# A change to a kernel

A Trainium2 kernel in Tile. Each change is traced through the code before it is run; then its result is given, and at the end why.

## The inputs

From the reference program:

~~~python
D_MODEL = 1024
BATCH = 1
SEQ = 256
DEPTH = 2
CTX_LEN = 256
GRID_W = 64
EPS = 1e-6
N_HEADS = 8
HEAD_DIM = 64
V_DIM = 2 * HEAD_DIM
Q_WIDTH = N_HEADS * 2 * HEAD_DIM
K_WIDTH = N_HEADS * 2 * HEAD_DIM
V_WIDTH = N_HEADS * V_DIM
ATTN_WIDTH = V_WIDTH
Q_BLOCK = 128
ROPE_THETA = 10000.0
AXIS_DIM = HEAD_DIM // 2
ROPE_PAIRS = AXIS_DIM // 2
POOL_WINDOWS = (2, 4, 8, 16)
POOL_GROUPS = len(POOL_WINDOWS)
POOL_WIDTH = 512
POOL_GROUP_DIM = POOL_WIDTH // POOL_GROUPS
N_BRANCHES = 2
OFF_POOL = 0
OFF_Q = OFF_POOL + POOL_WIDTH
OFF_K = OFF_Q + Q_WIDTH
OFF_V = OFF_K + K_WIDTH
OFF_G = OFF_V + V_WIDTH
IN_WIDTH = OFF_G + N_BRANCHES * D_MODEL
D_FF = 2752
N_EXPERTS = 8
TOP_K = 2
D_FF_EXPERT = 1408
N_DENSE = (DEPTH + 1) // 2
N_MOE = DEPTH // 2
kernel_name = "hybrid_pool_diffattn_moe_dit"
_drawn_inputs = setup_inputs
def setup_inputs(seed: int = 0) -> dict:
    key = jax.random.key(seed)
    ks = iter(jax.random.split(key, 32))
    def nrm(shape, scale):
        return jax.random.normal(next(ks), shape, jnp.float32) * scale
    D = D_MODEL
    return {
        "x": nrm((BATCH, SEQ, D), 1.0),
        "c": nrm((BATCH, D), 1.0),
        "ctx": nrm((BATCH, CTX_LEN, D), 1.0),
        "c_ctx": nrm((D,), 1.0),
        "w_mod": nrm((DEPTH, D, 6 * D), 0.5 * D ** -0.5),
        "b_mod": nrm((DEPTH, 6 * D), 0.02),
        "norm1_g": 1.0 + nrm((DEPTH, D), 0.02),
        "norm2_g": 1.0 + nrm((DEPTH, D), 0.02),
        "w_in": nrm((DEPTH, D, IN_WIDTH), D ** -0.5),
        "pool_w": nrm((DEPTH, POOL_GROUPS, POOL_GROUP_DIM, POOL_GROUP_DIM), POOL_GROUP_DIM ** -0.5),
        "pool_scale": 1.0 + nrm((DEPTH, POOL_WIDTH), 0.1),
        "lam_q1": nrm((DEPTH, HEAD_DIM), 0.1),
        "lam_k1": nrm((DEPTH, HEAD_DIM), 0.1),
        "lam_q2": nrm((DEPTH, HEAD_DIM), 0.1),
        "lam_k2": nrm((DEPTH, HEAD_DIM), 0.1),
        "subln_g": 1.0 + nrm((DEPTH, V_DIM), 0.02),
        "w_pool_proj": nrm((DEPTH, POOL_WIDTH, D), POOL_WIDTH ** -0.5),
        "w_attn_proj": nrm((DEPTH, ATTN_WIDTH, D), ATTN_WIDTH ** -0.5),
        "w_out": nrm((DEPTH, D, D), D ** -0.5),
        "ffn_w1": nrm((N_DENSE, D, D_FF), D ** -0.5),
        "ffn_w3": nrm((N_DENSE, D, D_FF), D ** -0.5),
        "ffn_w2": nrm((N_DENSE, D_FF, D), D_FF ** -0.5),
        "router_w": nrm((N_MOE, D, N_EXPERTS), D ** -0.5),
        "moe_w1": nrm((N_MOE, N_EXPERTS, D, D_FF_EXPERT), D ** -0.5),
        "moe_w3": nrm((N_MOE, N_EXPERTS, D, D_FF_EXPERT), D ** -0.5),
        "moe_w2": nrm((N_MOE, N_EXPERTS, D_FF_EXPERT, D), D_FF_EXPERT ** -0.5),
        "final_g": 1.0 + nrm((D,), 0.02),
    }
def setup_inputs(seed=0):
    import zlib
    import numpy as np
    out = dict(_drawn_inputs(seed))
    spreads = {}
    factors = {'norm1_g': 5.57,
     'norm2_g': 3.097,
     'lam_q1': 5.113,
     'lam_k1': 5.009,
     'lam_q2': 5.644,
     'lam_k2': 5.085,
     'subln_g': 7.727,
     'final_g': 2.796}
    for name, (base, spread) in spreads.items():
        noise = np.random.default_rng([zlib.crc32(name.encode()), seed]).standard_normal(out[name].shape)
        drawn = base * np.exp(spread * noise) if base else spread * noise
        out[name] = __import__('jax').numpy.asarray(drawn.astype(out[name].dtype))
    for name, factor in factors.items():
        out[name] = (out[name] * factor).astype(out[name].dtype)
    return out
~~~

## The kernel

This version passes the check below. Parts that the changes do not touch are left out, as marked.

~~~python
import math
from contextlib import ExitStack
import numpy as np
import concourse.bass as bass
import concourse.tile as tile
from concourse import mybir
F32 = mybir.dt.float32
F32R = mybir.dt.float32r
I32 = mybir.dt.int32
BF = mybir.dt.bfloat16
AF = mybir.ActivationFunctionType
OP = mybir.AluOpType
AX = mybir.AxisListType
PSUM = bass.MemoryType.PSUM
D, T, NT, KD = 1024, 256, 512, 8
NH, HD, PW, GRID = 8, 64, 512, 64
DFF, NE, DFE = 2752, 8, 1408
EPS = 1e-6
WINDOWS = (2, 4, 8, 16)
FF_GROUPS = ((0, 6), (6, 12), (12, 18), (18, 22))
MOE_COLS = ((0, 512), (512, 512), (1024, 384))
MOD_PE = (0, 2)
SHUF = [(j + 16) % 32 for j in range(32)]
C_BMOD, C_G1, C_G2, C_PS, C_SUB, C_LAM, C_L = 0, 48, 56, 64, 68, 69, 73
C_FIN, C_EPS, C_N = 2 * C_L, 2 * C_L + 8, 2 * C_L + 9
K_COS, K_SIN, K_ID, K_TRI, K_INV, K_IOTA, K_LT, K_N = 0, 256, 512, 640, 768, 1792, 2048, 2112
def lam_init(l):
    return 0.8 - 0.6 * math.exp(-0.3 * l)
# ... lines 29 to 48 left out
class Stream:
    def __init__(self):
        self.parts, self.at, self.n = [], {}, 0
    def add(self, key, a):
        if a is not None:
            self.parts.append(np.ascontiguousarray(a, dtype=a.dtype).reshape(128, -1))
            n = self.parts[-1].shape[1]
            self.at[key] = (self.n, n)
            self.n += 128 * n
    def flat(self):
        return np.concatenate([p.ravel() for p in self.parts])
def blk(w):
    return w.reshape(-1, 128, w.shape[1]).transpose(1, 0, 2)
def lay_out(i):
    s = Stream()
    wm = i["w_mod"][0][:, :2 * D].reshape(D, 2, 4, 256).transpose(0, 2, 1, 3).reshape(D, 4, 512)
    for g in MOD_PE:
        for kh in (0, 4):
            s.add(("mod0", g, kh), blk(wm[:, g])[:, kh:kh + 4])
    for l in range(2):
        wm = i["w_mod"][l].T.reshape(6, KD, 128, D)
        for c in range(6):
            for k in range(KD):
                if l or c > 1 or k // 2 not in MOD_PE:
                    s.add(("mod", l, c, k), wm[c, k])
        w = i["w_in"][l]
        u, q, kk, v, g = np.split(w, [512, 1536, 2560, 3584], axis=1)
        for j in range(0, 4, 2):
            s.add(("u", l, j), np.stack([blk(u[:, (j + a) * 128:(j + a + 1) * 128]) for a in (0, 1)], 1))
        for h in range(NH):
            c = slice(h * 128, (h + 1) * 128)
            s.add(("qk", l, h), np.stack([blk(q[:, c]), blk(kk[:, c])], 1))
        for h in range(0, NH, 2):
            s.add(("v", l, h), blk(v[:, h * 128:(h + 2) * 128]))
        for j in range(KD):
            c = slice(j * 128, (j + 1) * 128)
            s.add(("g", l, j), np.stack([blk(g[:, :D][:, c]), blk(g[:, D:][:, c])], 1))
        for j in range(KD):
            c = slice(j * 128, (j + 1) * 128)
            s.add(("ap", l, j), np.concatenate([blk(i["w_attn_proj"][l][:, c]), blk(i["w_pool_proj"][l][:, c])], 1))
        for j in range(0, KD, 2):
            ww = i["w_out"][l]
            s.add(("o", l, j), np.stack([blk(ww[:, (j + a) * 128:(j + a + 1) * 128]) for a in (0, 1)], 1))
        s.add(("pw", l), i["pool_w"][l].transpose(1, 0, 2))
    w1, w3, w2 = i["ffn_w1"][0], i["ffn_w3"][0], i["ffn_w2"][0]
    for f in range(21):
        c = slice(f * 128, (f + 1) * 128)
        s.add(("f13", f), np.stack([blk(w1[:, c]), blk(w3[:, c])], 1))
    s.add(("f13", 21), blk(np.concatenate([w1[:, 2688:], w3[:, 2688:]], 1)))
    w2p = blk(np.concatenate([w2, np.zeros((64, D), np.float32)], 0))
    for a, b in FF_GROUPS:
        x = w2p[:, a:b].reshape(128, b - a, KD, 128).transpose(0, 2, 1, 3).reshape(128, KD * (b - a), 128)
        for c in range(0, x.shape[1], 16):
            s.add(("f2", a, c), x[:, c:c + 16])
    for e in range(NE):
        for nm, ww in (("m1", i["moe_w1"][0, e]), ("m3", i["moe_w3"][0, e])):
            b = blk(ww)
            for c0, cn in MOE_COLS:
                for kh in (0, 4):
                    s.add((nm, e, c0, kh), b[:, kh:kh + 4, c0:c0 + cn])
        b = blk(i["moe_w2"][0, e])
        for f in range(0, 11, 2):
            s.add(("m2", e, f), b[:, f:f + 2])
    return s
def vectors(i):
    v = np.zeros((128, C_N), np.float32)
    for l in range(2):
        o = l * C_L
        v[:, o + C_BMOD:o + C_BMOD + 48] = i["b_mod"][l].reshape(48, 128).T
        v[:, o + C_G1:o + C_G1 + 8] = i["norm1_g"][l].reshape(8, 128).T
        v[:, o + C_G2:o + C_G2 + 8] = i["norm2_g"][l].reshape(8, 128).T
        v[:, o + C_PS:o + C_PS + 4] = i["pool_scale"][l].reshape(4, 128).T
        v[:, o + C_SUB] = i["subln_g"][l]
        for j, n in enumerate(("lam_q1", "lam_q2", "lam_k1", "lam_k2")):
            v[:64, o + C_LAM + j] = i[n][l]
    v[:, C_FIN:C_FIN + 8] = i["final_g"].reshape(8, 128).T
    v[:, C_EPS] = EPS
    return v
class Kern:
    def __init__(self, tc, st, ins, out, at):
        self.tc, self.nc, self.st, self.ins, self.out, self.at = tc, tc.nc, st, ins, out, at
        self.n = 0
    def name(self, s):
        self.n += 1
        return f"{s}_{self.n}"
    def t(self, pool, shape, dt=F32, tag=None, bufs=None):
        return pool.tile(shape, dt, name=self.name(tag), tag=tag, bufs=bufs)
    def setup(self, mods):
        nc, tc, st = self.nc, self.tc, self.st
        self.cp = st.enter_context(tc.tile_pool(name="consts", bufs=1))
        self.wp = st.enter_context(tc.tile_pool(name="weights", bufs=1))
        self.pg = st.enter_context(tc.tile_pool(name="pages", bufs=1))
        self.np = st.enter_context(tc.tile_pool(name="norm", bufs=1))
        self.ps = st.enter_context(tc.tile_pool(name="psum", bufs=1, space=PSUM))
        self.mp = mods.enter_context(tc.tile_pool(name="mods", bufs=1))
        cp = self.cp
        self.silc = cp.tile([128, KD, 2], F32, name="silc")
        nc.sync.dma_start(self.silc, self.ins["cc"])
        self.vec = cp.tile([128, C_N], F32, name="vec")
        nc.sync.dma_start(self.vec, self.ins["vec"])
        nc.scalar.activation(self.silc, self.silc, AF.Silu)
        self.sil = self.mp.tile([128, 2, D], F32, name="sil")
        for j, n in enumerate(("c", "c_ctx")):
            a = self.ins[n]
            nc.gpsimd.dma_start(self.sil[:, j], bass.AP(tensor=a.tensor, offset=a.offset, ap=[[0, 128], [1, D]]))
        nc.scalar.activation(self.sil, self.sil, AF.Silu)
        self.ident = cp.tile([128, 128], F32, name="ident")
        nc.gpsimd.dma_start(self.ident, self.ins["cst"][:, K_ID:K_ID + 128])
        self.mod = [cp.tile([128, 6, KD, 2], F32, name=f"mod{l}") for l in range(2)]
        self.modA = cp.tile([128, 2, 2, KD, 2], F32, name="modA")
        self.lamc = cp.tile([128, 2, 4], F32, name="lamc")
    def late_consts(self):
        nc, cp = self.nc, self.cp
        self.rot = cp.tile([128, 512], F32, name="rot")
        nc.sync.dma_start(self.rot, self.ins["cst"][:, K_COS:K_COS + 512])
    def ones(self):
        nc, cp = self.nc, self.cp
        self.onesD = cp.tile([128, 128], F32, name="onesD")
        nc.vector.memset(self.onesD, 1.0 / D)
        self.onesH = cp.tile([128, 128], F32, name="onesH")
        nc.vector.memset(self.onesH, 1.0 / 128)
        self.ones1 = cp.tile([128, 128], F32, name="ones1")
        nc.vector.memset(self.ones1, 1.0)
    def col(self, l, c):
        return self.vec[:, l * C_L + c:l * C_L + c + 1]
    def bank(self, tag):
        return self.t(self.ps, [128, 512], F32, tag=tag, bufs={"mm": 3, "sc": 3, "tr": 1, "o": 1}[tag])
    def anybank(self):
        self.rr = (getattr(self, "rr", -1) + 1) % 8
        return self.bank(("mm", "sc", "mm", "sc", "tr", "mm", "sc", "o")[self.rr])
    def src(self, key):
        o, n = self.at[key]
        a = self.ins["wst"]
        return bass.AP(tensor=a.tensor, offset=a.offset + o, ap=[[n, 128], [1, n]]), n
    def rawtile(self, pool=None):
        self.nraw = getattr(self, "nraw", 0) + 1
        if pool and self.nraw % 4 == 0:
            return self.t(pool, [128, 2048], F32, tag="raw2", bufs=1)
        return self.t(self.wp, [128, 2048], F32, tag="raw", bufs=3)
    def wload(self, key, pool=None):
        nc = self.nc
        ap, n = self.src(key)
        raw = self.rawtile(pool)
        nc.sync.dma_start(raw[:, :n], ap)
        return self.split_w(raw, n)
    def split_w(self, raw, n, step=1024):
        nc, r = self.nc, []
        for c in range(0, n, step):
            m = min(step, n - c)
            hi = self.t(self.wp, [128, 1024], F32R, tag="whi", bufs=4)
            lo = self.t(self.wp, [128, 1024], F32R, tag="wlo", bufs=4)
            nc.scalar.copy(hi[:, :m], raw[:, c:c + m])
            nc.vector.tensor_sub(lo[:, :m], raw[:, c:c + m], hi[:, :m].bitcast(F32))
            r.append((hi, lo))
        return r
    def split(self, x, hi, lo):
        self.nc.scalar.copy(hi, x)
        return self.nc.vector.tensor_sub(lo, x, hi.bitcast(F32))
    def mm3(self, out, a, b, start, stop):
        mm = self.nc.tensor.matmul
        mm(out, a[0], b[0], start=start, stop=False)
        mm(out, a[0], b[1], start=False, stop=False)
        mm(out, a[1], b[0], start=False, stop=stop)
    @staticmethod
    def wb(halves, b, n=128):
        per = 1024 // n
        hi, lo = halves[b // per]
        s = slice((b % per) * n, (b % per + 1) * n)
        return hi[:, s], lo[:, s]
    def mod_tile(self, l, c, k, ctx=True):
        nc = self.nc
        ap, n = self.src(("mod", l, c, k))
        raw = self.t(self.mp, [128, D], F32, tag="mraw", bufs=2)
        nc.sync.dma_start(raw, ap)
        for s in range(2 if ctx else 1):
            junk = self.t(self.mp, [128, D], BF, tag="junk", bufs=1)
            nc.vector.scalar_tensor_tensor(junk, raw, 1.0, self.sil[:, s], op0=OP.mult, op1=OP.mult,
                                           accum_out=self.mod[l][:, c, k, s:s + 1])
        n = 2 if ctx else 1
        nc.vector.tensor_scalar_add(self.mod[l][:, c, k, :n], self.mod[l][:, c, k, :n],
                                    self.col(l, C_BMOD + c * 8 + k))
        if c in (1, 4):
            self.nc.vector.tensor_scalar(self.modA[:, l, c // 4, k, :n], self.mod[l][:, c, k, :n], 1.0,
                                         self.col(l, (C_G1, C_G2)[c // 4] + k), op0=OP.add, op1=OP.mult)
    def lam(self):
        nc = self.nc
        for l in range(2):
            p = self.t(self.cp, [128, 2], F32, tag="lamp", bufs=2)
            o = l * C_L + C_LAM
            nc.vector.tensor_mul(p, self.vec[:, o:o + 2], self.vec[:, o + 2:o + 4])
            b = self.bank("o")
            nc.tensor.matmul(b[:, :2], self.ones1, p, start=True, stop=True)
            e = self.t(self.cp, [128, 2], F32, tag="lame", bufs=2)
            nc.scalar.activation(e, b[:, :2], AF.Exp)
            nc.vector.tensor_sub(self.lamc[:, l, 0:1], e[:, 1:2], e[:, 0:1])
            nc.vector.tensor_scalar(self.lamc[:, l, 1:2], self.lamc[:, l, 0:1], -lam_init(l), None, op0=OP.add)
            nc.vector.tensor_scalar(self.lamc[:, l, 2:3], self.col(l, C_SUB), 1.0 - lam_init(l), None, op0=OP.mult)
    def mod_rows(self, g, kh, b=None):
        nc = self.nc
        b = b or self.bank("tr")
        ap, n = self.src(("mod0", g, kh))
        raw = self.rawtile()
        nc.sync.dma_start(raw, ap)
        for k in range(4):
            nc.tensor.matmul(b[:2], self.silc[:, kh + k], raw[:, k * 512:(k + 1) * 512],
                             start=kh + k == 0, stop=kh + k == KD - 1)
        return b
    def mod_cols(self, g, b):
        nc = self.nc
        row = self.t(self.np, [2, 512], F32, tag="row", bufs=1)
        nc.scalar.copy(row, b[:2])
        bt = self.bank("o")
        for j in range(4):
            nc.tensor.transpose(bt[:, 2 * j:2 * j + 2], row[:, j * 128:(j + 1) * 128], self.ident[:2, :2])
        k = 2 * g
        bv = bt[:, :8].rearrange("p (c k s) -> p c k s", c=2, k=2)
        for c in range(2):
            o = C_BMOD + c * 8 + k
            nc.vector.tensor_add(self.mod[0][:, c, k:k + 2], bv[:, c],
                                 self.vec[:, o:o + 2, None].to_broadcast([128, 2, 2]))
        nc.vector.scalar_tensor_tensor(self.modA[:, 0, 0, k:k + 2], self.mod[0][:, 1, k:k + 2], 1.0,
                                       self.vec[:, C_G1 + k:C_G1 + k + 2, None].to_broadcast([128, 2, 2]),
                                       op0=OP.add, op1=OP.mult)
    def tables(self):
        self.tc.keep_in_program_order(self.nc.scalar.preload_act_table_set("natural_log_exp_and_others"))
    def rstd(self, x):
        nc = self.nc
        acc = None
        b = self.bank("o")
        for k in range(KD):
            sq = self.t(self.np, [128, T], F32, tag="sq", bufs=2)
            nc.scalar.activation(sq, x[k], AF.Square)
            if k == 0:
                self.tables()
            if k == KD - 1:
                nc.tensor.matmul(b[:, :T], self.onesD, acc, start=True, stop=False)
                nc.tensor.matmul(b[:, :T], self.onesD, sq, start=False, stop=True)
            elif acc is None:
                acc = sq
            else:
                a2 = self.t(self.np, [128, T], F32, tag="acc", bufs=2)
                nc.vector.tensor_add(a2, acc, sq)
                acc = a2
        return self.invsqrt(b[:, :T])
    def invsqrt(self, b):
        nc = self.nc
        r = self.t(self.np, [128, T], F32, tag="rstd", bufs=2)
        nc.scalar.activation(r, b, AF.Ln, bias=self.vec[:, C_EPS:C_EPS + 1])
        nc.scalar.activation(r, r, AF.Exp, scale=-0.5)
        q = self.t(self.np, [128, T], F32, tag="sq", bufs=2)
        nc.vector.scalar_tensor_tensor(q, b, EPS, r, op0=OP.add, op1=OP.mult)
        nc.vector.scalar_tensor_tensor(q, q, -0.5, r, op0=OP.mult, op1=OP.mult)
        nc.vector.scalar_tensor_tensor(r, q, 1.5, r, op0=OP.add, op1=OP.mult)
        return r
    def scaled(self, x, gain, r):
        u = self.t(self.np, [128, T], F32, tag="u", bufs=3)
        self.nc.vector.scalar_tensor_tensor(u, x, gain, r, op0=OP.mult, op1=OP.mult)
        return u
    def page(self, n=512, dt=F32):
        return self.t(self.pg, [128, n], dt, tag="pg", bufs=28)
    def half_pages(self, n, count):
        per, r = 512 // n, []
        for i in range(0, count, per):
            p = self.page()
            r += [p[:, j * n:(j + 1) * n] for j in range(per)]
        return r
    def modulate(self, x, l, which, k, s, r, h):
        nc = self.nc
        c = slice(s * T, (s + 1) * T)
        u = self.scaled(x[k][:, c], self.modA[:, l, which, k, s:s + 1], r)
        shift = self.mod[l][:, 3 * which, k, s:s + 1]
        hi, lo = h[k]
        nc.scalar.activation(hi[:, c], u, AF.Identity, bias=shift)
        nc.vector.scalar_tensor_tensor(lo[:, c], u, shift, hi[:, c].bitcast(F32), op0=OP.add, op1=OP.subtract)
    def h_pages(self):
        return [(self.page(NT, F32R), self.page(NT, F32R)) for _ in range(KD)]
    def modulated(self, x, l, which):
        r = [self.rstd([xk[:, s * T:(s + 1) * T] for xk in x]) for s in range(2)]
        h = self.h_pages()
        for s in range(2):
            for k in range(KD):
                self.modulate(x, l, which, k, s, r[s], h)
        return h
    @staticmethod
    def cols(h, a, b):
        return h[0][:, a:b], h[1][:, a:b]
    def proj(self, out, w, b0, h, n, c0=0):
        for k in range(KD):
            self.mm3(out[:, c0:n], self.wb(w, b0 + k), self.cols(h[k], c0, n), k == 0, k == KD - 1)
    def start(self, pool, x):
        nc = self.nc
        b = self.bank("sc")
        self.tables()
        for k in range(KD):
            sq = self.t(pool, [128, NT], F32, tag="sq0", bufs=2)
            nc.scalar.activation(sq, x[k], AF.Square)
            nc.tensor.matmul(b, self.onesD, sq, start=k == 0, stop=k == KD - 1)
        r = [self.invsqrt(b[:, s * T:(s + 1) * T]) for s in range(2)]
        h = self.h_pages()
        w, banks, made = {}, [self.bank(t) for t in ("mm", "mm", "mm", "sc")], set()
        def weights(j):
            raw = self.rawtile()
            nc.sync.dma_start(raw, self.src(("u", 0, j))[0])
            w[j] = self.split_w(raw, 2048)
        for k in range(KD):
            for s in range(2):
                c = slice(s * T, (s + 1) * T)
                nc.vector.tensor_mul(x[k][:, c], x[k][:, c], r[s])
        def tile(*ks):
            for k in ks:
                u = self.t(pool, [128, NT], F32, tag="u0", bufs=2)
                for s in range(2):
                    c = slice(s * T, (s + 1) * T)
                    nc.scalar.activation(u[:, c], x[k][:, c], AF.Identity, scale=self.modA[:, 0, 0, k, s:s + 1],
                                         bias=self.mod[0][:, 0, k, s:s + 1])
                self.split(u, *h[k])
            for j in w:
                take(j, ks)
        def take(j, ks):
            for a in range(2):
                for k in ks:
                    n = len([1 for c in made if c[0] == j + a])
                    made.add((j + a, k))
                    self.mm3(banks[j + a], self.wb(w[j], a * 8 + k), h[k], n == 0, n == KD - 1)
        def gemv(k):
            self.mod_tile(0, 0, k)
            self.mod_tile(0, 1, k)
        ga = self.mod_rows(0, 0)
        gemv(2)
        self.mod_rows(0, 4, ga)
        self.mod_cols(0, ga)
        weights(0)
        tile(2)
        gemv(3)
        tile(0, 1)
        gb = self.mod_rows(2, 0)
        weights(2)
        tile(3)
        take(2, (2, 0, 1))
        gemv(6)
        self.mod_rows(2, 4, gb)
        self.mod_cols(2, gb)
        tile(6)
        gemv(7)
        tile(4, 5)
        tile(7)
        self.late_consts()
        self.lam()
        py, steps = self.pool_steps(pool, 0, h, NT, banks)
        for st in steps:
            st()
        return h, py
    def pool_steps(self, pool, l, h, n, banks=None):
        nc = self.nc
        inv = self.t(pool, [128, 4 * T], F32, tag="inv", bufs=1)
        nc.sync.dma_start(inv, self.ins["cst"][:, K_INV:K_INV + 4 * T])
        pw = self.t(pool, [128, 2, 512], F32R, tag="pw", bufs=1)
        pwr, pwh, pwl = self.t(self.wp, [128, 2048], F32, tag="raw", bufs=3)[:, :512], pw[:, 0], pw[:, 1]
        nc.sync.dma_start(pwr, self.src(("pw", l))[0])
        ns = n // T
        W = T + 16
        if l:
            out = [self.t(self.l1, [128, NT], F32R, tag="py", bufs=4) for _ in range(4)]
            out = [(y[:, :T], y[:, T:]) for y in out]
        else:
            out = self.half_pages(n, 4)
        w = {}
        def step(g):
            if banks:
                b = banks[g]
            else:
                if g % 2 == 0:
                    w[0] = self.wload(("u", l, g))
                b = self.bank(("mm", "sc")[g % 2])
                self.proj(b, w[0], (g % 2) * 8, h, n)
            u = self.t(pool, [128, ns, W], F32, tag="u", bufs=2)
            nc.gpsimd.memset(u[:, :, 0:8], 0.0)
            nc.gpsimd.memset(u[:, :, W - 8:W], 0.0)
            nc.scalar.copy(u[:, :, 8:8 + T], b[:, :n].rearrange("p (s t) -> p s t", s=ns))
            s = u
            for lv in range(g + 1):
                m = (WINDOWS[g] - (2 << lv)) // 2
                a, z = 8 - m, 8 + T + m
                s2 = self.t(pool, [128, ns, W], F32, tag="s2", bufs=2)
                d0, d1 = (-1, 0) if lv == 0 else (-(1 << (lv - 1)), 1 << (lv - 1))
                nc.vector.tensor_add(s2[:, :, a:z], s[:, :, a + d0:z + d0], s[:, :, a + d1:z + d1])
                s = s2
            m = self.t(pool, [128, ns, T], F32, tag="m", bufs=2)
            nc.vector.tensor_mul(m, s[:, :, 8:8 + T], inv[:, None, g * T:(g + 1) * T].to_broadcast([128, ns, T]))
            nc.vector.tensor_sub(m, m, u[:, :, 8:8 + T])
            mh = self.t(pool, [128, n], F32R, tag="mh", bufs=2)
            ml = self.t(pool, [128, n], F32R, tag="ml", bufs=2)
            self.split(m.rearrange("p s t -> p (s t)"), mh, ml)
            if g == 0:
                self.split(pwr, pwh, pwl)
            b = self.bank("sc")
            c = slice(g * 128, (g + 1) * 128)
            self.mm3(b[:, :n], (pwh[:, c], pwl[:, c]), (mh, ml), True, True)
            if l:
                y = self.t(pool, [128, ns, T], F32, tag="m", bufs=2)[:, 0]
                nc.scalar.activation(y, b[:, :n], AF.Copy, scale=self.col(l, C_PS + g))
                self.split(y, *out[g])
            else:
                nc.scalar.activation(out[g], b[:, :n], AF.Copy, scale=self.col(l, C_PS + g))
        return out, [lambda g=g: step(g) for g in range(4)]
    def rope(self, pool, b, n, tag, scale):
        nc = self.nc
        f = self.t(pool, [128, 512], F32, tag="qf", bufs=2)
        sh = self.t(pool, [128, T], F32, tag="sh", bufs=2)
        nc.vector.stream_shuffle(sh, b[:, :T], SHUF)
        if scale == 1.0:
            nc.vector.tensor_mul(f[:, :T], b[:, :T], self.rot[:, :T])
            nc.vector.tensor_mul(sh, sh, self.rot[:, T:])
        else:
            nc.vector.scalar_tensor_tensor(f[:, :T], b[:, :T], scale, self.rot[:, :T], op0=OP.mult, op1=OP.mult)
            nc.vector.scalar_tensor_tensor(sh, sh, scale, self.rot[:, T:], op0=OP.mult, op1=OP.mult)
        nc.vector.tensor_add(f[:, :T], f[:, :T], sh)
        if n > T:
            nc.scalar.activation(f[:, T:n], b[:, T:n], AF.Copy, scale=scale)
        hi = self.t(pool, [128, n], F32R, tag=tag + "h", bufs=2)
        lo = self.t(pool, [128, n], F32R, tag=tag + "l", bufs=2)
        self.split(f[:, :n], hi[:, :n], lo[:, :n])
        return hi, lo
    def heads(self, pool, l, h, nq, between=None):
        nc = self.nc
        if l:
            out = [self.page(NT, F32R) for _ in range(NH)]
            out = [(y[:, :T], y[:, T:]) for y in out]
        else:
            out = self.half_pages(nq, NH)
        V = None
        for hd in range(NH):
            if hd % 2 == 0:
                wv = self.wload(("v", l, hd))
                V = (self.t(pool, [128, 4, 256], F32R, tag="vh", bufs=2),
                     self.t(pool, [128, 4, 256], F32R, tag="vl", bufs=2))
                for tt in range(0, 4, 2):
                    b = self.bank("mm")
                    for t2 in range(2):
                        for k in range(KD):
                            c = (tt + t2) * 128
                            self.mm3(b[:, t2 * T:(t2 + 1) * T], self.cols(h[k], c, c + 128), self.wb(wv, k, 256),
                                     k == 0, k == KD - 1)
                    self.split(b.rearrange("p (t c) -> p t c", t=2), V[0][:, tt:tt + 2], V[1][:, tt:tt + 2])
            wqk = self.wload(("qk", l, hd))
            bq = self.bank("mm")
            self.proj(bq, wqk, 0, h, nq)
            q = self.rope(pool, bq, nq, "q", HD ** -0.5)
            bk = self.bank("mm")
            self.proj(bk, wqk, 8, h, NT)
            k = self.rope(pool, bk, NT, "k", 1.0)
            c = slice(hd % 2 * 128, (hd % 2 + 1) * 128)
            if between:
                between(hd)
            self.attend(pool, l, q, k, (V[0][:, :, c], V[1][:, :, c]), nq, out[hd])
        return out
    def attend(self, pool, l, q, k, v, nq, y):
        nc = self.nc
        bo = self.bank("o")
        for s in range(nq // T):
            k0, nk = (0, NT) if s == 0 else (T, T)
            kt0, nkt = k0 // 128, nk // 128
            aT = (self.t(pool, [128, nkt, T], F32R, tag=f"aTh{s}", bufs=1),
                  self.t(pool, [128, nkt, T], F32R, tag=f"aTl{s}", bufs=1))
            for qt in range(2):
                c0 = s * T + qt * 128
                sm = self.t(pool, [128, 8], F32, tag="sm", bufs=4)
                es, bs = [], []
                for m in range(2):
                    r = slice(64 * m, 64 * m + 64)
                    b = self.bank("sc")
                    self.mm3(b[:, :nk], (q[0][r, c0:c0 + 128], q[1][r, c0:c0 + 128]),
                             (k[0][r, k0:k0 + nk], k[1][r, k0:k0 + nk]), True, True)
                    nc.vector.reduce_max(sm[:, m:m + 1], b[:, :nk], axis=AX.X, negate=True)
                    e = self.t(pool, [128, 512], F32, tag="e", bufs=3)
                    nc.scalar.activation(e[:, :nk], b[:, :nk], AF.Exp, bias=sm[:, m:m + 1],
                                         accum_out=sm[:, 4 + m:5 + m])
                    es.append(e)
                nc.vector.reciprocal(sm[:, 6:8], sm[:, 4:6])
                nc.vector.tensor_mul(sm[:, 7:8], sm[:, 7:8], self.lamc[:, l, 1:2])
                a = self.t(pool, [128, 512], F32, tag="a", bufs=2)
                nc.scalar.activation(a[:, :nk], es[0][:, :nk], AF.Copy, scale=sm[:, 6:7])
                nc.vector.scalar_tensor_tensor(a[:, :nk], es[1][:, :nk], sm[:, 7:8], a[:, :nk],
                                               op0=OP.mult, op1=OP.add)
                bt = self.bank("tr")
                for kt in range(nkt):
                    nc.tensor.transpose(bt[:, kt * 128:(kt + 1) * 128], a[:, kt * 128:(kt + 1) * 128], self.ident)
                c = slice(qt * 128, (qt + 1) * 128)
                self.split(bt[:, :nk].rearrange("p (k q) -> p k q", q=128), aT[0][:, :, c], aT[1][:, :, c])
            for kt in range(nkt):
                self.mm3(bo[:, s * T:(s + 1) * T], (v[0][:, kt0 + kt], v[1][:, kt0 + kt]),
                         (aT[0][:, kt], aT[1][:, kt]), kt == 0, kt == nkt - 1)
        sq = self.t(pool, [128, 512], F32, tag="e", bufs=3)
        nc.scalar.activation(sq[:, :nq], bo[:, :nq], AF.Square)
        bm = self.bank("tr")
        nc.tensor.matmul(bm[:, :nq], self.onesH, sq[:, :nq], start=True, stop=True)
        r = self.t(pool, [128, 512], F32, tag="e", bufs=3)
        nc.scalar.activation(r[:, :nq], bm[:, :nq], AF.Ln, bias=self.vec[:, C_EPS:C_EPS + 1])
        nc.scalar.activation(r[:, :nq], r[:, :nq], AF.Exp, scale=-0.5)
        yf = self.t(pool, [128, 512], F32, tag="a", bufs=2)[:, :nq] if l else y
        nc.vector.scalar_tensor_tensor(yf, bo[:, :nq], self.lamc[:, l, 2:3], r[:, :nq], op0=OP.mult, op1=OP.mult)
        if l:
            self.split(yf, *y)
    def merge(self, pool, l, h, pool_y, attn_y, n, x_load, fill=None):
        nc = self.nc
        asp, psp = [], []
        Y = []
        gates = {}
        def gate(j):
            wg = self.wload(("g", l, j))
            gates[j] = [self.anybank(), self.anybank()]
            for a in range(2):
                self.proj(gates[j][a], wg, 8 * a, h, n)
        gate(0)
        for j in range(KD):
            if j == 0 and l:
                psp, asp = pool_y, attn_y
            elif j == 0:
                for y in pool_y:
                    p = [self.t(pool, [128, n], F32R, tag="ysp", bufs=24) for _ in range(2)]
                    self.split(y, *p)
                    psp.append(p)
                for y in attn_y:
                    p = [self.t(pool, [128, n], F32R, tag="ysp", bufs=24) for _ in range(2)]
                    self.split(y, *p)
                    asp.append(p)
            if j + 1 < KD:
# ... lines 576 to 591 left out
            if n == T:
                y = self.t(pool, [128, NT], F32R, tag="y1", bufs=KD)
                y = (y[:, :T], y[:, T:])
            elif j < 6:
                y = (self.page(n, F32R), self.page(n, F32R))
            else:
                y = tuple(self.t(pool, [128, n], F32R, tag="y2", bufs=4) for _ in range(2))
            done = self.split(sg[0], *y)
# ... lines 600 to 603 left out
        wo = {}
        for js, cs in ((range(4), ((0, n),)), (range(4, KD), ((0, n),) if n == T else ((0, T), (T, n)))):
            for c0, c1 in cs:
                for j in js:
                    if j // 2 not in wo:
                        wo[j // 2] = self.wload(("o", l, j))
                    b = self.anybank()
# ... lines 611 to 615 left out
    def add_res(self, x, b, l, c, k, c0, c1):
        for s in range(c0 // T, c1 // T):
            r = slice(s * T, (s + 1) * T)
            self.nc.vector.scalar_tensor_tensor(x[:, r], b[:, r], self.mod[l][:, c, k, s:s + 1], x[:, r],
                                                op0=OP.mult, op1=OP.add)
    def ffn(self, pool, h, x, n, fill):
        nc = self.nc
        for f0, f1 in FF_GROUPS:
            ts = []
            for f in range(f0, f1):
                w = self.wload(("f13", f))
                cs = ((0, T), (T, n)) if f < 2 else ((0, n),)
                b1 = self.anybank()
                for c0, c1 in cs:
# ... lines 630 to 632 left out
                if f < 21:
# ... lines 634 to 638 left out
                    done = self.split(s1, *t)
                else:
                    s3 = self.t(pool, [64, n], F32, tag="s3", bufs=1)
                    nc.scalar.activation(s1[:64], b1[:64, :n], AF.Silu)
# ... lines 643 to 648 left out
            w = {}
            for c0, c1 in ((0, n),) if f1 < 22 else ((0, T), (T, n)):
                for j in range(KD):
                    b = self.anybank()
                    for f in range(nf):
                        i = j * nf + f
                        if i // 16 not in w:
                            w[i // 16] = self.wload(("f2", f0, i // 16 * 16))
                        m = 64 if f0 + f == 21 else 128
                        a = self.wb(w[i // 16], i % 16)
                        self.mm3(b[:, c0:c1], (a[0][:m], a[1][:m]),
                                 (ts[f][0][:m, c0:c1], ts[f][1][:m, c0:c1]), f == 0, f == nf - 1)
                    self.add_res(x[j], b, 0, 5, j, c0, c1)
    def route(self, pool, x):
# ... lines 663 to 670 left out
        r = self.rstd(x)
        self.tok = [[[self.page(512, F32R) for _ in range(2)] for _ in range(2)] for _ in range(2)]
        bl = [self.bank("mm") for _ in range(2)]
        bt = {}
# ... lines 675 to 730 left out
    def gather(self, pool, p, slot0):
        nc = self.nc
        e = 2 * p
        P = self.t(pool, [128, 2, 2, 128], F32R, tag="P", bufs=2)
# ... lines 735 to 739 left out
        for k in range(KD):
            b = self.anybank() if p == 0 else self.bank(("o", "mm")[k % 2])
            c = slice(k % 4 * 128, (k % 4 + 1) * 128)
            for i in range(2):
# ... lines 744 to 748 left out
        PT = self.page(512, F32R).rearrange("p (a t) -> p a t", a=2)
# ... lines 750 to 766 left out
    def scatter(self, x, sel, og, last):
        nc = self.nc
        for k in range(0, KD, 2):
            b = self.anybank() if last else self.bank("o")
            for kk in (k, k + 1):
                n, m = 0, 2 * len(og)
# ... lines 773 to 779 left out
    def hidden(self, pool, e, hg, tT, ci):
# ... lines 781 to 783 left out
        for nm in ("m1", "m3"):
            b = self.bank("mm")
            for kh in (0, 4):
                ap, n = self.src((nm, e, c0, kh))
                raw = self.rawtile(pool)
                nc.sync.dma_start(raw[:, :n], ap)
                w = self.split_w(raw, n, 2 * cn)
                for k in range(4):
                    hi, lo = w[k // 2]
                    c = slice((k % 2) * cn, (k % 2 + 1) * cn)
                    self.mm3(b[:, :cn], (hg[0][:, kh + k], hg[1][:, kh + k]), (hi[:, c], lo[:, c]),
                             kh + k == 0, kh + k == KD - 1)
            bs.append(b)
# ... lines 797 to 804 left out
    def project(self, pool, e, tT, gcol):
        nc = self.nc
        bo = [self.bank("sc") for _ in range(2)]
        for f in range(0, 11, 2):
            w = self.wload(("m2", e, f), pool)
            for ff in range(f, min(f + 2, 11)):
                hi, lo = w[ff - f]
                for i in range(2):
                    c = slice(i * 512, (i + 1) * 512)
                    self.mm3(bo[i], (tT[0][:, ff], tT[1][:, ff]), (hi[:, c], lo[:, c]), ff == 0, ff == 10)
        og = [[self.page(512, F32R) for _ in range(2)] for _ in range(2)]
        for i in range(2):
            o = self.t(pool, [128, 512], F32, tag="mt", bufs=2)
# ... lines 818 to 824 left out
        def hidden(e, ci):
            if e < NE:
                if ci == 0:
                    tTs[e] = [self.t(pool, [128, 11, 128], F32R, tag=f"tT{i}", bufs=2) for i in range(2)]
                self.hidden(pool, e, sel[e // 2][e % 2][0], tTs[e], ci)
# ... lines 830 to 843 left out
    def run(self):
# ... lines 845 to 855 left out
        def fill(n, after):
            with tc.issue_after(after.ins):
                for f in [next(fillers, None) for _ in range(n)]:
                    if f:
                        self.mod_tile(*f)
        with tc.tile_pool(name="start", bufs=1) as sp:
            x = []
            for k in range(KD):
                x.append(self.t(sp, [128, NT], F32, tag="x0", bufs=KD))
                nc.sync.dma_start(x[k], xin[:, k])
            h, py = self.start(sp, x)
        with tc.tile_pool(name="heads0", bufs=1) as hp:
            ay = self.heads(hp, 0, h, NT)
        with tc.tile_pool(name="merge0", bufs=1) as mp:
            def x_load(after):
                x = []
                with tc.issue_after(after.ins):
                    for k in range(KD):
                        x.append(self.page())
                        nc.scalar.dma_start(x[k], xin[:, k])
                return x
            x = self.merge(mp, 0, h, py, ay, NT, x_load, fill)
        h = self.modulated(x, 0, 1)
        with tc.tile_pool(name="ffn", bufs=1) as fp:
            self.ffn(fp, h, x, NT, fill)
        assert next(fillers, None) is None
        mods.close()
# ... lines 883 to 886 left out
        with tc.tile_pool(name="l1", bufs=1) as self.l1:
            with tc.tile_pool(name="heads1", bufs=1) as hp:
                py, steps = self.pool_steps(hp, 1, h, T)
                steps = iter(steps)
                def between(hd):
                    if hd >= NH - 2:
                        next(steps)()
                        next(steps)()
                ay = self.heads(hp, 1, h, T, between)
            with tc.tile_pool(name="merge1", bufs=1) as mp:
                self.merge(mp, 1, h, py, ay, T, lambda after: xl)
        with tc.tile_pool(name="moe", bufs=1) as ep:
# ... lines 899 to 904 left out
        with tc.tile_pool(name="fin", bufs=1) as ep:
# ... lines 906 to 911 left out
def kernel(**inputs):
# ... lines 913 to 917 left out
    arrays = {
        "wst": st.flat(),
        "xT": np.ascontiguousarray(xx.reshape(NT, KD, 128).transpose(2, 1, 0)),
        "cc": np.ascontiguousarray(np.stack([i["c"].reshape(KD, 128).T, i["c_ctx"].reshape(KD, 128).T], 2)),
        "c": np.ascontiguousarray(i["c"].reshape(1, D)),
# ... lines 923 to 928 left out
    aps = {n: nc.dram_tensor(n, a.shape, F32, kind="ExternalInput").ap() for n, a in arrays.items()}
    out = nc.dram_tensor("outT", (128, KD, T), F32, kind="ExternalOutput").ap()
    with tile.TileContext(nc) as tc, ExitStack() as es:
        Kern(tc, es, aps, out, st.at).run()
    r = _run(nc, [arrays], core_ids=[0])
# ... lines 934 to 936 left out
~~~

## The check

Each version is built for the chip and then run in the instruction-level simulator with its race detector on. The run must end, and the outputs must be finite and agree with the reference within bounds. A version can fail by a data race, a semaphore race, a deadlock, NaN or inf, wrong values, a read of memory that it has not written, or a refusal by the build. The simulator fills memory that was never written with NaN and refuses most reads of bytes that still belong to an earlier tile. Tile gives a tile its slot at its first write; tiles of one tag take their slots in the order in which the code first writes them, while other ready work may be reordered; a deadlock over slots is found when the kernel is built. The race detector takes semaphore waits and drains, with what follows from them, as order. Queue order serves between TensorE's matmuls and transposes, except in the row-tile case below; on another engine it does not order a compute instruction's write after an earlier compute instruction's read, whatever the distance. It also counts as data races, when nothing orders them, two engines on one PSUM bank and 32-partition quadrant, reads included; two matmuls from different row tiles of one tiling mode into one bank and quadrant; and two Pool instructions in which different Q7 cores both read or both write the same 16 partitions, the cores being counted from each operand's start partition. A wait on an engine's compute instruction covers its earlier compute instructions. Most reads of SBUF or PSUM bytes last written under another tensor's name are refused, padding included.

## Change 1, to the kernel above

~~~diff
--- before.py
+++ after.py
@@ -191,12 +191,11 @@
         raw = self.rawtile(pool)
         nc.sync.dma_start(raw[:, :n], ap)
         return self.split_w(raw, n)
-    def split_w(self, raw, n, step=1024):
+    def split_w(self, raw, n, step=1024, pool=None):
         nc, r = self.nc, []
         for c in range(0, n, step):
             m = min(step, n - c)
-            hi = self.t(self.wp, [128, 1024], F32R, tag="whi", bufs=4)
-            lo = self.t(self.wp, [128, 1024], F32R, tag="wlo", bufs=4)
+            hi, lo = (self.t(pool or self.wp, [128, 1024], F32R, tag=t, bufs=2 if pool else 4) for t in ("whi", "wlo"))
             nc.scalar.copy(hi[:, :m], raw[:, c:c + m])
             nc.vector.tensor_sub(lo[:, :m], raw[:, c:c + m], hi[:, :m].bitcast(F32))
             r.append((hi, lo))
@@ -340,8 +339,11 @@
         b = self.bank("sc")
         self.tables()
         for k in range(KD):
-            sq = self.t(pool, [128, NT], F32, tag="sq0", bufs=2)
-            nc.scalar.activation(sq, x[k], AF.Square)
+            sq = self.t(pool, [128, NT], F32, tag="sq0", bufs=3)
+            if k % 2:
+                nc.scalar.activation(sq, x[k], AF.Square)
+            else:
+                nc.vector.tensor_mul(sq, x[k], x[k])
             nc.tensor.matmul(b, self.onesD, sq, start=k == 0, stop=k == KD - 1)
         r = [self.invsqrt(b[:, s * T:(s + 1) * T]) for s in range(2)]
         h = self.h_pages()
@@ -349,14 +351,14 @@
         def weights(j):
             raw = self.rawtile()
             nc.sync.dma_start(raw, self.src(("u", 0, j))[0])
-            w[j] = self.split_w(raw, 2048)
+            w[j] = self.split_w(raw, 2048, pool=pool if j else None)
         for k in range(KD):
             for s in range(2):
                 c = slice(s * T, (s + 1) * T)
                 nc.vector.tensor_mul(x[k][:, c], x[k][:, c], r[s])
         def tile(*ks):
             for k in ks:
-                u = self.t(pool, [128, NT], F32, tag="u0", bufs=2)
+                u = self.t(pool, [128, NT], F32, tag="sq0", bufs=3)
                 for s in range(2):
                     c = slice(s * T, (s + 1) * T)
                     nc.scalar.activation(u[:, c], x[k][:, c], AF.Identity, scale=self.modA[:, 0, 0, k, s:s + 1],
@@ -370,28 +372,19 @@
                     n = len([1 for c in made if c[0] == j + a])
                     made.add((j + a, k))
                     self.mm3(banks[j + a], self.wb(w[j], a * 8 + k), h[k], n == 0, n == KD - 1)
-        def gemv(k):
-            self.mod_tile(0, 0, k)
-            self.mod_tile(0, 1, k)
-        ga = self.mod_rows(0, 0)
-        gemv(2)
-        self.mod_rows(0, 4, ga)
-        self.mod_cols(0, ga)
-        weights(0)
-        tile(2)
-        gemv(3)
-        tile(0, 1)
-        gb = self.mod_rows(2, 0)
-        weights(2)
-        tile(3)
-        take(2, (2, 0, 1))
-        gemv(6)
-        self.mod_rows(2, 4, gb)
-        self.mod_cols(2, gb)
-        tile(6)
-        gemv(7)
-        tile(4, 5)
-        tile(7)
+        for g, j in zip(MOD_PE, (0, 2)):
+            b = self.mod_rows(g, 0)
+            self.mod_rows(g, 4, b)
+            self.mod_cols(g, b)
+            weights(j)
+            if j:
+                take(j, sorted({c[1] for c in made}))
+            tile(2 * g, 2 * g + 1)
+        for k in range(KD):
+            if k // 2 not in MOD_PE:
+                self.mod_tile(0, 0, k)
+                self.mod_tile(0, 1, k)
+                tile(k)
         self.late_consts()
         self.lam()
         py, steps = self.pool_steps(pool, 0, h, NT, banks)
@@ -436,8 +429,7 @@
             m = self.t(pool, [128, ns, T], F32, tag="m", bufs=2)
             nc.vector.tensor_mul(m, s[:, :, 8:8 + T], inv[:, None, g * T:(g + 1) * T].to_broadcast([128, ns, T]))
             nc.vector.tensor_sub(m, m, u[:, :, 8:8 + T])
-            mh = self.t(pool, [128, n], F32R, tag="mh", bufs=2)
-            ml = self.t(pool, [128, n], F32R, tag="ml", bufs=2)
+            mh, ml = (self.t(pool, [128, n], F32R, tag=t, bufs=2) if l else self.page(n, F32R) for t in ("mh", "ml"))
             self.split(m.rearrange("p s t -> p (s t)"), mh, ml)
             if g == 0:
                 self.split(pwr, pwh, pwl)
~~~

### Trace

1. The hunks, in order.
 - `split_w` gains `pool=None`. With a pool, tags `whi`/`wlo` come from it with `bufs=2`; otherwise from `self.wp` with 4.
 - Squares in `start`: `sq0` goes from 2 to 3 slots, and even k moves to `nc.vector.tensor_mul(sq, x[k], x[k])`.
 - `weights(j)` passes the start pool for j = 2 only.
 - `u` in `tile` moves from tag `u0` to `sq0`, 3 slots.
 - The hand-placed sequence of `mod_rows`, `gemv`, `weights`, `tile`, `take` becomes two loops. Banks `tr`, `o`, three `mm` and one `sc` are touched.
 - `pool_steps`: `mh`/`ml` at l = 0 become pages (tag `pg`, 28 slots); at l = 1 they stay in the pool.

2. `split_w`. With n = 2048 and step 1024 there are two trips, c = 0 and c = 1024. Each makes one `hi` and one `lo` of [128, 1024]. For `weights(2)` that is two tiles per tag in two slots, so nothing waits inside the call. Both trips have m = 1024, so the whole tile is written before reading. `wb(w[j], a*8+k)` has per = 8, so it takes `halves[a]` and column block k, in range. The callers `wload` and `hidden` pass no pool and keep the old path. The generators read only `self`, `pool`, `l`, `n` and their own `t`.

3. Space: does the start pool still fit? Per partition, before: x0 16384, sq0 4096, u0 4096, inv 4096, pw 4096, u 2×2×272×4/2 per slot pair. One u slot is [2, 272] fp32 = 2176 bytes, so u is 4352; s2 is 4352, m 4096, and mh plus ml 8192.
 After: x0 16384, sq0 6144, whi 8192, wlo 8192, inv 4096, pw 4096, u 4352, s2 4352, m 4096. The sum is 59904 bytes.
 The pool opened next in the same place is `heads0`, under the same open pools, since `mods.close()` comes after the FFN. Its tags: vh 8192, vl 8192, qf 4096, sh 2048, qh, ql, kh, kl 4 × 4096 = 16384, aTh0 and aTl0 8192, aTh1 and aTl1 4096, e 6144, a 4096, sm 128. The sum is 61568. That pool fits in the passing kernel, and 59904 is smaller, so the new start pool fits as well.

4. Squares. `sq` and `x[k]` are fp32 in SBUF starting at partition 0, so the vector operands are legal and share a quadrant. Eight tiles rotate through three slots. Tile 3 (ScalarE) takes the slot of tile 0 (VectorE) after the matmul on tile 0 has read it, and that matmul waited for the VectorE write.
 Does the later in-place `nc.vector.tensor_mul(x[k][:, c], x[k][:, c], r[s])` now race with VectorE's own earlier read of `x[k]`? VectorE queue order would not serve. But `r` comes from `Ln` of bank `b`, which follows the accumulation over every `sq`, and each of those matmuls followed the `sq` write. The VectorE steps in `invsqrt` wait for that ACT result, so the chain orders read before write.

5. Table load. `self.tables()` stands before the loop as before. The Silu activations are earlier in program order. Now the first ACT operation after it is `Square` for k = 1 instead of k = 0; `Ln` and `Exp` follow still later. The set needed does not change.

6. `u` in `sq0`. Shape and dtype equal those of `sq`. Each u is written in both halves by ACT, then read by `split`: an ACT copy and a VectorE subtract. Three later, ACT writes the same slot. Could ACT's write pass ACT's own read? The subtract reads `hi`, so it waits for the copy; the slot is released on its accessors, and a wait on the subtract covers the copy. The first u tiles follow the last squares, whose readers are matmuls that need nothing from `tile`. This closes.

7. First trip, g = 0, j = 0. `mod_rows(0, 0)` puts four matmuls in the `tr` bank with start at kh + k = 0; `mod_rows(0, 4, b)` adds four and stops at 7. `mod_cols(0, b)` fills `mod[0][:, 0:2, 0:2]` and `modA[:, 0, 0, 0:2]`. `weights(0)` makes w = {0}. `if j:` is false. `tile(0, 1)` reads exactly those columns, writes h[0] and h[1], then `take(0, (0, 1))`. Inside `tile` the name j is local. Rebinding `b` harms nothing, since `r` was already built from the earlier bank and no closure reads `b`.

8. Second trip, g = 2, j = 2. `mod_rows(2, 0)` takes `tr` again after `row` was copied from it. `mod_cols` fills columns 4:6. `weights(2)` adds w[2]. `take(2, sorted({0, 1}))` starts banks 2 and 3 with k = 0, 1, whose pages are written. The set is built before `made` is changed. `tile(4, 5)` then takes both j = 0 and j = 2.
 The last loop runs k = 2, 3, 6, 7: `mod_tile(0, 0, k)` and `(0, 1, k)` write shift and `modA`, then `tile(k)` reads them. `lay_out` holds those keys, as it keeps c ≤ 1 just where `k // 2 not in MOD_PE`.
 Each of the four banks receives k in the order 0, 1, 4, 5, 2, 3, 6, 7. The count n runs 0 to 7, so there is one start at n = 0 and one stop at n = 7, with 24 matmuls per bank. Each group has a whole bank, so no start clears another group's bits; the Trainium skill puts the clearing at one 2 KiB bank times the quadrants written.

9. Slots along code order, for a deadlock.
 - `raw` (3): two for g = 0, weights(0), two for g = 2, weights(2), then `pwr`. Each is consumed by lines before the fourth-next request; `pwr` lives until step 0, and no step with `banks` loads more.
 - `wp` `whi`/`wlo`: w[0] holds two of four; w[2] sits in the start pool.
 - `mraw` 2 and `junk` 1: each is used by its own `mod_tile`.
 - PSUM: `mm` three held; `sc` one held for banks[3] while the steps use the remaining two; `o` passes from `mod_cols` to `lam`.
 A straight run in code order always finds a free slot, so no cycle appears.

10. Pages for `mh`/`ml`. h takes 16, the pool outputs 4 (`half_pages(512, 4)`, one each), and four steps take 2 each: 28 in all, equal to `bufs=28`. The first-write order is h, then mh, ml, out per step, with no reuse up to there. `heads` asks for 8 more. Live then are 16 + 4, and the eight mh/ml pages are released after their `mm3` reads, which depend on nothing in `heads`. So those eight serve, and 28 are live at the peak.
 n = 512 there, so each page is filled whole before its matmuls read it as F32R; the reader uses the same tile object. At l = 1, n = 256 and the pool tags are as before.

11. Reuse of start's space by `heads0`: w[2] is last read in the `take` calls, before the bank copies in the steps. It is a pool tile like `pw`, so its release goes the same way, and `heads0` tiles are written before being read.

12. Left out: constants, parts of `run`, `merge`, `ffn`, `route` and the experts. None is altered, and the printed calls keep their arguments.

13. Weighing. No fault was found. Values change only by the summation order of the u projection. The riskiest new access is the `mh`/`ml` page use at a full 28 slots; it closes on the `mm3` into `bank("sc")`, which frees those pages before `heads` needs them. Space closes against the 61568 bytes of `heads0`. The forecast is a pass.

Verdict before the run: it passes the check (chance of passing: 90 in 100).

### Result

The version passed the check.

## Why change 1 passed

A near version deadlocked:

~~~text
DeadlockException: Deadlock detected!
Tile pg_1806_9223 (needed by I-9225, InstTensorTensor from kernel.py::205) is waiting for a slot of tag 'pg' of pool 'pages' (bufs=28); all of that tag's slots are held by pg_1418_7289, pg_1419_7290, pg_1420_7291, pg_1421_7292, pg_1422_7293, pg_1423_7294, pg_1424_7295, pg_1425_7296, pg_1426_7297, pg_1427_7298, pg_1428_7299, pg_1429_7300, pg_1430_7301, pg_1431_7302, pg_1432_7303, pg_1433_7304, pg_1450_7369, pg_1451_7370, pg_1452_7371, pg_1453_7372, pg_1461_7396, pg_1462_7397, pg_1463_7398, pg_1464_7399, pg_1465_7400, pg_1466_7401, pg_1467_7402, pg_1805_9222.
[cut]
~~~

From that version to this one:

~~~diff
--- before.py
+++ after.py
@@ -430,5 +430,5 @@
             nc.vector.tensor_mul(m, s[:, :, 8:8 + T], inv[:, None, g * T:(g + 1) * T].to_broadcast([128, ns, T]))
             nc.vector.tensor_sub(m, m, u[:, :, 8:8 + T])
-            mh, ml = self.page(n, F32R), self.page(n, F32R)
+            mh, ml = (self.t(pool, [128, n], F32R, tag=t, bufs=2) if l else self.page(n, F32R) for t in ("mh", "ml"))
             self.split(m.rearrange("p s t -> p (s t)"), mh, ml)
             if g == 0:
~~~

The place most likely to break is the `pg` tag with its `bufs=28`. At l = 0 the pages are 16 for h, 4 for the pool outputs and at most 8 for mh/ml, exactly 28. The last eight come free after their `mm3`, so the eight head outputs fit.

Layer 1 has no such room. The conditional `if l else self.page(n, F32R)` keeps mh/ml there in the `heads1` pool.

The near version used pages in both layers. Its message lists 16 consecutive pages (pg_1418 to pg_1433, likely h), four (pg_1450 to pg_1453, likely made in left-out lines of `run`), seven (pg_1461 to pg_1467, likely outputs of heads 0 to 6) and pg_1805: 28. `between` runs two steps before the attention of head 6 and two before head 7. At head 6 there were 26 held, so one pair fitted. At head 7 there were 27: mh took the last slot, and ml, pg_1806, waited at the `tensor_sub` of `split`. The mh page is freed only by an `mm3` that needs ml; the h and head pages are still read in `merge`.

The deciding rule comes from the code and the message: tiles needed together must fit the tag's slots. The build stopped, so no program existed.

On a chip. No chip run of this version is shown, and a pass in the simulator leaves that open.

The trace in hindsight. Step 10 decided it: 16 + 4 + 8 = 28 at layer 0, and layer 1 stays on the pool tags. It gave layer 1 no page count, though that is where the near version stuck.

Step 9 is true but too loose in "before the fourth-next request": with three `raw` slots, the third request after a tile can already need its slot; the listed order still closes.

Step 13 is unsupported in "Values change only by the summation order of the u projection": the even-k squares also move from `AF.Square` on ScalarE to `tensor_mul` on VectorE. Whether their bits differ is not run.

The byte totals 59904 and 61568 recount correctly. Step 3 is false in "u 2×2×272×4/2 per slot pair": that product is 2176 bytes, one slot, and a pair is the 4352 it goes on to use. The pass settles the slot and space doubts for this build.

To carry over. When temporaries move into a shared page tag in a helper that both layers call, count the pages live at each call site, at the last interleaved call too, and include every tile that one consumer needs at once.
